# A change to a kernel

A Trainium2 kernel in raw Bass. Each change is traced through the code before it is run; then its result is given, and at the end why.

## The inputs

From the reference program:

~~~python
D_MODEL = 1024
BATCH = 1
SEQ = 512
DEPTH = 1
DEC_BATCH = 1
DEC_SEQ = 2048
PAST_LEN = 128
D_PLE = 256
RW_HEADS = 8
RW_HEAD_DIM = 64
RW_WIDTH = RW_HEADS * RW_HEAD_DIM
W_LORA = 64
A_LORA = 64
RW_CONV_COLS = 3 * RW_WIDTH + 2 * W_LORA + A_LORA
DA_HEADS = 4
DA_QK_DIM = 64
DA_V_DIM = 2 * DA_QK_DIM
DA_WIDTH = DA_HEADS * DA_V_DIM
MIX_WIDTH = RW_WIDTH + DA_WIDTH
IN_COLS = RW_CONV_COLS + RW_WIDTH + 4 * DA_WIDTH
CONV_WIDTH = 3
Q_BLOCK = 128
NORM_EPS = 1e-6
LN_X_EPS = 64e-5
KK_EPS = 1e-12
ALIBI_MAX_BIAS = 8.0
kernel_name = 'hybrid_rwkv7_diffattn_encoder'
_drawn_inputs = setup_inputs
def setup_inputs(seed: int = 0) -> dict:
    key = jax.random.key(seed)
    ks = jax.random.split(key, 32)
    f32 = jnp.float32
    def nrm(k, shape, s):
        return s * jax.random.normal(k, shape, f32)
    return {
        'x_prompt': nrm(ks[0], (BATCH, SEQ, D_MODEL), 1.0),
        'x_sample': nrm(ks[1], (DEC_BATCH, DEC_SEQ, D_MODEL), 1.0),
        'p_prompt': nrm(ks[2], (DEPTH, BATCH, SEQ, D_PLE), 1.0),
        'p_sample': nrm(ks[3], (DEPTH, DEC_BATCH, DEC_SEQ, D_PLE), 1.0),
        'norm_pre': 1.0 + nrm(ks[4], (DEPTH, D_MODEL), 0.05),
        'w_in': nrm(ks[5], (DEPTH, D_MODEL, IN_COLS), D_MODEL ** -0.5),
        'w_out': nrm(ks[6], (DEPTH, MIX_WIDTH, D_MODEL), MIX_WIDTH ** -0.5),
        'rw_conv_w': jnp.array([0.25, 1.0, 0.25], f32)[None, :, None]
                     + nrm(ks[7], (DEPTH, CONV_WIDTH, RW_CONV_COLS), 0.05),
        'rw_conv_b': nrm(ks[8], (DEPTH, RW_CONV_COLS), 0.01),
        'rw_w0': nrm(ks[9], (DEPTH, 2, RW_WIDTH), 1.0) - 0.5,
        'rw_w_up': nrm(ks[10], (DEPTH, 2, W_LORA, RW_WIDTH), 0.5 * W_LORA ** -0.5),
        'rw_a0': nrm(ks[11], (DEPTH, RW_WIDTH), 0.1),
        'rw_a_up': nrm(ks[12], (DEPTH, A_LORA, RW_WIDTH), 0.5 * A_LORA ** -0.5),
        'rw_k_k': 0.85 + nrm(ks[13], (DEPTH, RW_WIDTH), 0.05),
        'rw_k_a': 1.0 + nrm(ks[14], (DEPTH, RW_WIDTH), 0.05),
        'rw_r_k': nrm(ks[15], (DEPTH, RW_HEADS, RW_HEAD_DIM), 0.1),
        'rw_ln_g': 1.0 + nrm(ks[16], (DEPTH, RW_WIDTH), 0.05),
        'rw_ln_b': nrm(ks[17], (DEPTH, RW_WIDTH), 0.01),
        'da_q_norm': 1.0 + nrm(ks[18], (DEPTH, 2, DA_QK_DIM), 0.05),
        'da_k_norm': 1.0 + nrm(ks[19], (DEPTH, 2, DA_QK_DIM), 0.05),
        'da_lambda': nrm(ks[20], (DEPTH, 4, DA_QK_DIM), 0.1),
        'da_subln': 1.0 + nrm(ks[21], (DEPTH, DA_V_DIM), 0.05),
        'ple_proj': nrm(ks[22], (DEPTH, D_PLE, D_MODEL), D_PLE ** -0.5),
        'ple_norm': 1.0 + nrm(ks[23], (DEPTH, D_MODEL), 0.05),
        'ple_gate_w': nrm(ks[24], (DEPTH, D_MODEL, D_MODEL), D_MODEL ** -0.5),
        'ple_gate_b': nrm(ks[25], (DEPTH, D_MODEL), 0.01),
    }
def setup_inputs(seed=0):
    import zlib
    import numpy as np
    out = dict(_drawn_inputs(seed))
    spreads = {}
    factors = {'rw_conv_b': 8.0,
     'rw_a0': 3.01,
     'rw_k_k': 43.654,
     'rw_ln_g': 3.323,
     'rw_ln_b': 35.426,
     'da_q_norm': 4.342,
     'da_k_norm': 4.274,
     'da_subln': 4.184,
     'ple_norm': 2.705,
     'ple_gate_b': 35.044}
    for name, (base, spread) in spreads.items():
        noise = np.random.default_rng([zlib.crc32(name.encode()), seed]).standard_normal(out[name].shape)
        drawn = base * np.exp(spread * noise) if base else spread * noise
        out[name] = __import__('jax').numpy.asarray(drawn.astype(out[name].dtype))
    for name, factor in factors.items():
        out[name] = (out[name] * factor).astype(out[name].dtype)
    return out
~~~

## The kernel

This version passes the check below. Parts that the changes do not touch are left out, as marked.

~~~python
import concourse.bass as bass
from concourse import mybir
from contextlib import ExitStack
F32 = mybir.dt.float32
ALU = mybir.AluOpType
ACT = mybir.ActivationFunctionType
AX = mybir.AxisListType
D_MODEL = 1024
D_PLE = 256
RW_HEADS, RW_DIM = 8, 64
RW_WIDTH = RW_HEADS * RW_DIM
LORA = 64
CONV_COLS = 3 * RW_WIDTH + 3 * LORA
DA_HEADS, DA_DIM = 4, 64
DA_WIDTH = DA_HEADS * 2 * DA_DIM
IN_COLS = CONV_COLS + RW_WIDTH + 4 * DA_WIDTH
P = 128
KC = D_MODEL // P
LAM_INIT = 0.8 - 0.6
# ... lines 20 to 23 left out
class Phase:
    def __init__(self, nc, name):
        self.nc, self.name, self.ctx, self.sems = nc, name, ExitStack(), []
# ... lines 27 to 33 left out
    def sb(self, name, shape):
        return self.ctx.enter_context(self.nc.sbuf_tensor(f"{self.name}_{name}", shape, F32))
    def banks(self, name, n):
        return [self.ctx.enter_context(self.nc.psum_tensor(f"{self.name}_{name}{i}", [P, 512], F32)) for i in range(n)]
    def sem(self, name):
        self.sems.append(self.nc.alloc_semaphore(f"{self.name}_{name}"))
        return self.sems[-1]
class Steps:
    def __init__(self, eng, sem, base):
        self.eng, self.sem, self.base, self.n = eng, sem, base, 0
# ... lines 44 to 49 left out
PK_AR, PK_BK, PK_V, PK_RKK, PK_END = 0, 512, 1024, 1152, 1280
A_SLOT, R_SLOT = (0, 1), (1, 0)
DECAY_MID = 38.82
def vector_table(nc, rows, psum, eng_dma, sem, conv_w, conv_b, w0, a0, k_k, k_a, r_k):
    n = 0
    def load(dst, src):
        nonlocal n
        eng_dma.dma_start(dst, src).then_inc(sem, 16)
        n += 1
# ... lines 59 to 64 left out
    for at, v in ((T_A0, a0[0]), (T_KK, k_k[0]), (T_KA, k_a[0])):
# ... lines 66 to 68 left out
def conv_phase(nc, w, x_pair, tokens, sequences, x_d, norm_pre, w_in, ident_d, uT_d, packs, ablk, w_up, a_up, vectors, table, full):
    BT = 512
    NB = tokens // BT
    NQ = BT // P
    G = RW_WIDTH // P
    NK = NB * G
    WIN = BT + 2
    HALF = WIN // 2
    NE = 2 * (NB - 1)
    with Phase(nc, "cv") as ph:
# ... lines 79 to 85 left out
        rows = ph.sb("rows", [T_END, P])
# ... lines 87 to 90 left out
        ident = ph.sb("ident", [P, P])
# ... lines 92 to 97 left out
        win = [ph.sb(f"win{i}", [P, 3, WIN]) for i in range(2)]
# ... lines 99 to 110 left out
        ab = ph.sb("ab", [P, 2, 2, NQ, 64])
# ... lines 112 to 114 left out
        am = ph.banks("am", 2)
        s = {n: ph.sem(n) for n in (
            "const", "lora", "tab", "cleared", "setup", "w_z", "w_r", "w_k", "w_v", "w_rest", "u_rest", "prod_last", "edge_in", "x_in0", "x_in1", "x_sq", "x_mean", "x_root", "x_step", "xn",
# ... lines 118 to 123 stand in the diff
        pk_v = packs[0:G * NB * NQ].rearrange("(g b q) p n -> g b p q n", g=G, q=NQ)
        ab_v = ablk.rearrange("b (d g q h i) (s t) -> g d h b (i s) q t", d=2, h=2, g=G, q=NQ, i=2, t=64)
# ... lines 126 to 128 left out
        R, V = 0, 1
# ... lines 130 to 148 left out
        def _(sp):
# ... lines 150 to 162 left out
            def load(c):
                sp.wait_ge(s["xt_ready"], E + 2 * c - 2)
                sp.dma_start(x[c % 2][:, :], x_v[c]).then_inc(s[f"x_in{c % 2}"], 16)
# ... lines 166 to 181 left out
            def store_corners(k):
                b, g = k // G, k % G
# ... lines 184 to 190 stand in the diff
            for k in range(NK):
                if k + 5 < NT:
# ... lines 193 to 216 left out
        def _(pool):
# ... lines 218 to 249 left out
        def _(act):
# ... lines 251 to 264 left out
            def first(dst, src, m, signal):
# ... lines 266 to 280 left out
            def column(k, i):
# ... lines 282 to 292 left out
                dst = kc[k % 2][:, :] if i == 1 else vr[k % 3][:, V if i else R, :, :].rearrange("p q t -> p (q t)")
                first(dst, win[k % 2][:, i, :], 4 * i + g, "first")
            def root(k):
                act.wait_ge(s["var_ready"], k + 1)
                nc.scalar.activation(st8[:, 1, :], st8[:, 0, :], ACT.Sqrt).then_inc(s["root_ready"], 1)
            def decays(k):
# ... lines 299 to 304 left out
                at = (k % G) * NB * NQ + (k // G) * NQ + 1
# ... lines 306 to 312 left out
            def square(k):
                act.wait_ge(s["conv"], 3 * k + 2)
                if k:
                    act.wait_ge(s["ss_ready"], k)
# ... lines 317 to 325 stand in the diff
                act.wait_ge(s["x_mean"], 1)
                nc.scalar.activation(xs[0:NE, 4, 2:3], xs[0:NE, 4, 1:2], ACT.Sqrt).then_inc(s["x_root"], 1)
# ... lines 328 to 359 left out
        def _(dve):
            st = Steps(dve, s["step"], 0)
# ... lines 362 to 585 left out
            nc.tensor.transpose(stb[:, 0:T_END], rows[:, :], ident[0:T_END, 0:T_END]).then_inc(s["tr_ready"], 1)
# ... lines 587 to 610 left out
def rest_phase(nc, w_in_place, first_u, tokens, uT_d, w_in, q_gain, k_gain, ident_d, q_kT, v_tok, gates, ablk, tblk, nblk):
    NT = tokens // P
    NJ = NT // 4
    G = RW_WIDTH // P
    B = 64
    SHORT = 9
    with Phase(nc, "rs") as ph:
# ... lines 618 to 624 left out
        ident = ph.sb("ident", [P, P])
# ... lines 626 to 635 left out
        block = ph.ctx.enter_context(nc.Block())
        w_v = w_in.rearrange("(k p) n -> p k n", p=P)
        v_v = v_tok.rearrange("(b p) c -> b p c", p=P)
# ... lines 639 to 706 left out
        def _(pool):
            for j in range(NJ):
                if j >= 2:
                    pool.wait_ge(s["stored"], 256 * (j - 1))
                nc.gpsimd.memset(tt[j % 2][:, :, :], 0.0).then_inc(s["cleared"], 1)
                pool.wait_ge(s["cleared"], 2 * j + 1)
                nc.gpsimd.memset(tt[j % 2][:, :, :].rearrange("p s t -> p (s t)")[:, ::B + 1], 1.0).then_inc(s["cleared"], 1)
# ... lines 714 to 756 left out
        def _(dve):
            st = Steps(dve, s["step"], 0)
            def solve(i):
                for j, k in pieces[i] if i < len(pieces) else []:
# ... lines 761 to 776 left out
                    last = nc.vector.tensor_tensor(target, target, part, ALU.add)
# ... lines 778 to 814 left out
        def _(pe):
            def turn(t):
                pe.wait_ge(s["qkn"], t + 1)
                for i in range(2):
                    if t:
                        pe.wait_ge(s["tr_evac"], 5 * t - (1 - i))
# ... lines 821 to 827 stand in the diff
                    pe.wait_ge(s[f"u_in{b % 2}"], 16 * (b // 2) + 16 * (b % 2))
                for u in range(5):
                    n = 5 * t + u
                    w, at = (w_in_place, 512 * u) if u < 3 else (w_gates, 512 * (u - 3))
# ... lines 832 to 837 left out
                            pe.wait_ge(s["tm_dve"], 2 * ((n - 4) // 5) + (n - 4) % 5 - 2)
# ... lines 839 to 844 stand in the diff
def unit_phase(nc, tokens, packs, tblk, nblk, carry, local, kept, ident_d, full):
    G = RW_WIDTH // P
    NCH = tokens // P
    NI = G * NCH
    with Phase(nc, "un") as ph:
        ident = ph.sb("ident", [P, P])
# ... lines 851 to 875 left out
        block = ph.ctx.enter_context(nc.Block())
# ... lines 877 to 888 left out
        def _(sp):
# ... lines 890 to 892 left out
            def load(n):
                par = n % 3
                sp.dma_start(pk[par][:, :], packs[n]).then_inc(s[f"in{par}"], 16)
                for i in range(2):
                    r = slice(64 * i, 64 * i + 64)
                    sp.dma_start(tt[par][r, :, 64 * i:64 * i + 64], t_v[n][i]).then_inc(s[f"in{par}"], 16)
                    sp.dma_start(tf[par][r, :, :], n_v[n][i][:, 2 * i:2 * i + 2, :]).then_inc(s[f"in{par}"], 16)
# ... lines 900 to 1035 left out
        def _(pe):
# ... lines 1037 to 1099 left out
            def outputs(n, par):
# ... lines 1101 to 1106 left out
                V = [vz[par][:, 64 + 64 * h:128 + 64 * h] for h in range(2)]
                for d in range(2):
                    at = 384 + 64 * d
# ... lines 1110 to 1126 left out
            def body(n, j, par, more):
# ... lines 1128 to 1134 left out
                applied(n, par)
                if more:
# ... lines 1137 to 1143 stand in the diff
        cb = [ph.sb(f"cb{i}", [P, 2, 256]) for i in range(4)]
        ysum = ph.sb("ysum", [P, NCH, G * P])
# ... lines 1146 to 1152 stand in the diff
        local_v = local.rearrange("(g c) p k n -> c k p g n", g=G)
        steps = [(i, first, t, (t, 2 * first + count - 1 - t), t - first >= count // 2)
# ... lines 1155 to 1160 left out
        def _(sp):
            for i, first, t, chunk, last in steps:
                if t >= 4:
# ... lines 1164 to 1169 stand in the diff
                i, first, t, chunk, last = step
                if not last:
                    for c in chunk:
                        act.dma_start(ysum[:, c, :].rearrange("p (g t) -> p g t", t=P), local_v[c][0]).then_inc(loaded[c], 16)
            for step in steps[0:3]:
                local_in(step)
            for i, first, t, chunk, last in steps:
                if t + 3 < NCH:
                    act.wait_ge(s["h_ready"], t + 1)
                    local_in(steps[t + 3])
                if last:
                    act.wait_ge(s["y_evac"], 2 * t + 2)
                    for c in chunk:
                        act.dma_start(y[c], ysum[:, c, :]).then_inc(s["stored"], 16)
            act.wait_ge(s["stored"], 16 * NCH)
        @block.vector
        def _(dve):
            for i, first, t, chunk, last in steps:
                if t == first:
                    if i:
                        dve.wait_ge(s["h_evac"], t + i)
                    nc.vector.memset(H[t % 2][:, :, :], 0.0).then_inc(s["h_evac"], 1)
                dve.wait_ge(s["h_ready"], t + 1)
                new, update = H[1 - t % 2], hb[t % 2][:, :].rearrange("p (u c) -> p u c", c=64)
                nc.vector.tensor_tensor(new[:, ::G, :], update[:, ::G, :], cb[t % 4][:, :, 192:256], ALU.add)
                for d in range(2):
                    ins = nc.vector.tensor_tensor(new[:, G * d + 1:G * d + G, :], update[:, G * d + 1:G * d + G, :],
                                                  kept[:, chunk[d]::NCH, d, 192:256], ALU.add)
                ins.then_inc(s["h_evac"], 1)
                dve.wait_ge(s["y_ready"], t + 1)
                if last:
                    dve.wait_ge(s["y_evac"], 2 * t)
                for d in range(2):
# ... lines 1203 to 1208 stand in the diff
                pe.wait_ge(s[f"carry{t % 4}"], 32 * (t // 4) + 32)
                pe.wait_ge(s["h_evac"], t + i + 1)
                old = H[t % 2]
                units = [(d, g, h) for d in range(2) for g in range(G) for h in range(2)]
                for d, g, h in units:
                    hs, u = slice(64 * h, 64 * h + 64), G * d + g
                    ins = nc.tensor.matmul(hb[t % 2][hs, 64 * u:64 * u + 64], carry_at(t, chunk, hs, d, g, P, P + 64), old[hs, u, :], start=True, stop=True)
                ins.then_inc(s["h_ready"], 1)
                if t >= 2:
                    pe.wait_ge(s["y_evac"], 2 * t - 2)
                for d, g, h in units:
# ... lines 1220 to 1226 stand in the diff
    NG = S // W
    GP = 2 * NG
# ... lines 1229 to 1238 stand in the diff
        attT = [ph.sb(f"attT{i}", [P, count, P]) for i in range(2)]
        o = [ph.sb(f"o{i}", [P, DA_WIDTH]) for i in range(2)]
        mx = ph.sb("mx", [P, 2, 2, 2])
        nm = ph.sb("nm", [P, 2, 2])
# ... lines 1243 to 1263 stand in the diff
        def ahead(n, j, par, h, more, d):
            if h + d < HD:
                return n, j, par, h + d
            return (n + 1, j + par, 1 - par, h + d - HD) if more else None
        def tiles(eng, body):
# ... lines 1269 to 1271 left out
                    body(j * 2 + 1, j, 1, True)
            body(count - 2, count // 2 - 1, 0, True)
# ... lines 1274 to 1294 stand in the diff
                    sp.wait_ge(s["sc_ready"], n * (4 * GP) + 4 * GP)
                    load_q(n + 2, par)
                sp.wait_ge(s["pv_evac"], n * 4 + 6)
                sp.dma_start(o_v[n], o[par][:, :]).then_inc(s[f"stored{par}"], 16)
# ... lines 1299 to 1316 stand in the diff
                act.wait_ge(s["nm_ready"], n * 8 + 2 * h + m + 1)
                t = scores_of(h, m)
                nc.scalar.activation(t[:, :], t[:, :], ACT.Exp, bias=nm[:, h % 2, m:m + 1],
                                     accum_out=rs[:, h % 2, m:m + 1]).then_inc(s["exp_done"], 1)
            act.wait_ge(s["wide1"], 1)
# ... lines 1322 to 1327 stand in the diff
                    if h == 0 and more:
                        distances(n + 1, 1 - par)
                    act.wait_ge(s["pv_ready"], n * 4 + h + 1)
                    for k in range(NB):
                        act.wait_ge(s["tp_ready"], n * (4 * NB) + NB * h + k + 1 + 4 * NB)
                        nc.scalar.copy(attT[h % 2][:, 4 * k:4 * k + 4, :].rearrange("p c q -> p (c q)"), tb[(k if NB > 1 else h) % 2][:, :]).then_inc(s["tp_evac"], 1)
# ... lines 1334 to 1339 left out
                    if h == 0:
                        act.wait_ge(s[f"stored{par}"], j * 16 + 16)
                    nc.scalar.activation(o[par][:, h * P:(h + 1) * P], pb[h % 2][:, 0:P], ACT.Copy, scale=ri[:, h % 2, 0:1]).then_inc(s["pv_evac"], 1)
            tiles(act, body)
# ... lines 1344 to 1362 stand in the diff
                    dve.wait_ge(s["att_done"], n * 4 + h - 1)
                dve.wait_ge(s["nd_ready"], n + 1)
                dve.wait_ge(s["tp_ready"], n * (4 * NB) + NB * h + NB)
                base = n * (4 * GP) + GP * h
# ... lines 1367 to 1375 left out
                    nc.vector.tensor_scalar(nm[:, i, m:m + 1], mx[:, i, m, 0:1], mx[:, i, m, NG - 1:NG], -1.0, ALU.max, ALU.mult).then_inc(s["nm_ready"], 1)
            def combine(n, h):
                i = h % 2
                dve.wait_ge(s["exp_done"], n * 8 + 2 * h + 2)
                nc.vector.reciprocal(ri[:, i, :], rs[:, i, :]).then_inc(s["att_step"], 1)
                dve.wait_ge(s["att_step"], n * 8 + 2 * h + 1)
                nc.vector.scalar_tensor_tensor(cf[:, i:i + 1], rs[:, i, 0:1], ri[:, i, 1:2], nlam[:, :], ALU.mult, ALU.mult).then_inc(s["att_step"], 1)
                dve.wait_ge(s["att_step"], n * 8 + 2 * h + 2)
# ... lines 1384 to 1389 stand in the diff
                    two = ahead(n, j, par, h, more, 2)
# ... lines 1391 to 1401 stand in the diff
                    pe.wait_ge(s[f"q{par}"], j * 16 + 16)
                if 0 in ks:
                    pe.wait_ge(s[f"k{h}"], 16)
                for k in ks:
                    for c in range(W // 512):
                        at = k * W + c * 512
                        for m in range(2):
                            rows = slice(64 * m, 64 * m + 64)
# ... lines 1410 to 1417 left out
            def body(n, j, par, more):
                for h in range(HD):
# ... lines 1420 to 1431 left out
                    for c in range(count):
                        last = nc.tensor.matmul(pb[h % 2][:, 0:P], attT[h % 2][:, c, :], v[:, c, h * P:(h + 1) * P], start=(c == 0), stop=(c == count - 1))
                    last.then_inc(s["pv_ready"], 1)
# ... lines 1435 to 1441 stand in the diff
    ln_g_d, ln_b_d, subln_d, ple_norm_d, gate_b_d = rows
    with Phase(nc, "fn") as ph:
# ... lines 1444 to 1458 stand in the diff
        mix = ph.sb("mix", [P, D_MODEL])
        mixT, hT, pT = ph.sb("mixT", [P, KC, P]), ph.sb("hT", [P, KC, P]), ph.sb("pT", [P, 2, P])
# ... lines 1461 to 1466 left out
        tr = ph.banks("tr", 2)
        hb = ph.banks("hb", 2)
# ... lines 1469 to 1476 stand in the diff
        o_v = o_tok.rearrange("(c p) n -> c p n", p=P)
        w_v = [w.rearrange("(k p) n -> p k n", p=P) for w in (w_out, gate_w, ple_proj)]
# ... lines 1479 to 1485 left out
        def _(sp):
            def load(n, par):
# ... lines 1488 to 1504 stand in the diff
                    sp.wait_ge(s["tr_ready"], n * 6 + 5)
                    load(n + 2, par)
                sp.wait_ge(s["out_ready"], n + 1)
                sp.dma_start(out_t[n], out[par][:, :]).then_inc(s[f"stored{par}"], 16)
            tiles(sp, body)
            for par in range(2):
                sp.wait_ge(s[f"stored{par}"], NT * 8 + 16)
        @block.scalar
        def _(act):
            act.sem_inc(s["tr_evac"], 1)
            def y_evac(n, q, bank):
                act.wait_ge(s["tr_ready"], q + 1)
# ... lines 1517 to 1524 stand in the diff
                nc.scalar.activation(junk[:, 0, :], yy[:, :], ACT.Square).then_inc(s["sq_done"], 1)
                act.wait_ge(s["var"], n + 1)
                nc.scalar.activation(st12[:, 2, :], st12[:, 1, :], ACT.Sqrt).then_inc(s["root"], 1)
            def evac(q, bank, dst, width=512):
                act.wait_ge(s["tr_ready"], q + 1)
                nc.scalar.copy(dst.rearrange("p k t -> p (k t)"), tr[bank][:, 0:width]).then_inc(s["tr_evac"], 1)
            def body(n, j, par, more):
# ... lines 1532 to 1548 left out
                if more2:
                    y_evac(n + 2, q + 5, 1 - one)
                    mix_stats(n + 2, j + 1, par)
# ... lines 1552 to 1563 stand in the diff
            for n, c in (("mixed", 1), ("en_done", 1), ("z_ready", 1), ("h_ready", 0), ("stored0", 16), ("stored1", 16)):
                if c:
                    dve.sem_inc(s[n], c)
            dve.wait_ge(s["rows"], 3 * 16)
            nc.vector.tensor_scalar(subln[:, 0:P], subln[:, 0:P], 0.5 * (1.0 - LAM_INIT), None, ALU.mult).then_inc(s["scaled"], 1)
            dve.wait_ge(s["scaled"], 1)
            nc.vector.tensor_copy(subln[:, P:512].rearrange("p (h c) -> p h c", h=3), subln[:, 0:P].unsqueeze(1).broadcast_to([P, 3, P])).then_inc(s["scaled"], 1)
            dve.wait_ge(s["scaled"], 2)
            PER = 13
            def per_head(v, heads):
# ... lines 1574 to 1586 stand in the diff
                tt(per_head(yy[:, :], 8), per_head(yy[:, :], 8), wide(st12[:, 0, 0:8], 8), ALU.subtract).then_inc(s["centred"], 1)
                dve.wait_ge(s["sq_done"], n * 2 + 1)
                st.step(nc.vector.tensor_reduce(st12[:, 0, 8:12], per_head(junk[:, 1, :], 4), AX.X, ALU.add))
                dve.wait_ge(s["sq_done"], n * 2 + 2)
# ... lines 1591 to 1602 left out
                nc.vector.scalar_tensor_tensor(mix[:, 0:512], yy[:, :], 0.5, gt[par][:, 0, :], ALU.mult, ALU.mult).then_inc(s["mixed"], 1)
# ... lines 1604 to 1608 left out
                    nc.vector.tensor_tensor(h[par][:, c], hb[i][:, :], x[par][:, c], ALU.add).then_inc(s["h_ready"], 1)
            def body(n, j, par, more):
# ... lines 1611 to 1633 left out
                nc.vector.scalar_tensor_tensor(zz[:, :], zz[:, :], 1.0, en[:, :], ALU.add, ALU.mult).then_inc(s["tail"], 1)
                dve.wait_ge(s[f"stored{par}"], j * 16 + 16)
# ... lines 1636 to 1651 stand in the diff
                    last = nc.tensor.transpose(tr[bank][:, k * P:(k + 1) * P], src, ident[:, :])
                last.then_inc(s["tr_ready"], 1)
            def product(banks, lhsT, w, kc, signal, each=True):
                for i in range(2):
                    for k in range(kc):
                        last = nc.tensor.matmul(banks[i][:, :], lhsT[:, k, :], w[:, k, i * HALF:(i + 1) * HALF], start=(k == 0), stop=(k == kc - 1))
# ... lines 1658 to 1665 stand in the diff
                transposes(q, bank, [mix[:, c] for c in cols[0:4]])
                transposes(q + 1, 1 - bank, [mix[:, c] for c in cols[4:8]])
            def body(n, j, par, more):
# ... lines 1669 to 1685 left out
                if more2:
                    y_in(j + 1, par, q + 5, 1 - one)
                pe.wait_ge(s["wg"], 16)
# ... lines 1689 to 1701 stand in the diff
          "rw_k_a", "rw_r_k", "rw_ln_g", "rw_ln_b", "da_q_norm", "da_k_norm", "da_lambda", "da_subln", "ple_proj", "ple_norm",
          "ple_gate_w", "ple_gate_b", "ident"]
def hybrid_encoder(nc, a, out, sequences):
    tokens = a["x"].shape[0]
    G = RW_WIDTH // P
    NI = G * (tokens // P)
# ... lines 1708 to 1710 left out
    q_kT = scratch("q_kT", (2 * DA_WIDTH, tokens))
    v_tok = scratch("v_tok", (tokens, DA_WIDTH))
    gates = [scratch(f"gate{i}", (tokens, 512)) for i in range(2)]
# ... lines 1714 to 1717 left out
    carry = scratch("carry", (tokens // P, P, 2, 256))
    local = scratch("local", (NI, P, 2, P))
    y = scratch("y", (tokens // P, P, RW_WIDTH))
    o_tok = scratch("o_tok", (tokens, DA_WIDTH))
    with ExitStack() as ctx:
# ... lines 1723 to 1726 left out
        x_pair = stage.enter_context(nc.sbuf_tensor("x_pair", [P, 2 * D_MODEL], F32))
        conv_phase(nc, w, x_pair, tokens, sequences, a["x"], a["norm_pre"], a["w_in"][0], a["ident"], uT_d, packs, ablk, a["rw_w_up"], a["rw_a_up"],
# ... lines 1729 to 1743 stand in the diff
    from concourse.bass_utils import run_bass_kernel_spmd
    nc = bacc.Bacc("TRN2", target_bir_lowering=False, num_devices=1)
# ... lines 1746 to 1758 left out
~~~

## The check

Each version is built for the chip and then run in the instruction-level simulator with its race detector on. The run must end, and the outputs must be finite and agree with the reference within bounds. A version can fail by a data race, a semaphore race, a deadlock, NaN or inf, wrong values, a read of memory that it has not written, or a refusal by the build. The simulator fills memory that was never written with NaN and refuses most reads of bytes that still belong to an earlier tile.

## Change 1, to the kernel above

~~~diff
--- before.py
+++ after.py
@@ -118,6 +118,7 @@
             "xt_ready", "xt_evac", "edge_ready", "u_ready", "u_stored", "pj_ready", "pj_evac", "zfirst", "zconv", "tz", "first", "conv", "lg_ready", "th_ready",
             "sq_ready", "ss_ready", "var_ready", "root_ready", "rb_ready", "tr_ready", "table_ready", "scanned", "exp_done", "packed", "prod", "am_ready", "am_evac",
             "pk_stored", "ab_stored", "step")}
+        ab_last = win[NK % 2][:, 0:2, 0:512].rearrange("p d (h q t) -> p d h q t", h=2, q=NQ)
         block = ph.ctx.enter_context(nc.Block())
         x_v = x_d.rearrange("(c p) d -> c p d", p=P)
         w_v = w_in.rearrange("(k p) n -> p k n", p=P)
@@ -184,7 +185,8 @@
                 sp.wait_ge(s["am_evac"], 2 * k + 2)
                 for d in range(2):
                     for h in range(2):
-                        sp.dma_start(ab_v[g][d][h][b], ab[:, d, h, :, :]).then_inc(s["ab_stored"], 16)
+                        src = ab[:, d, h, :, :] if k < NK - 1 else ab_last[:, d, h, :, :]
+                        sp.dma_start(ab_v[g][d][h][b], src).then_inc(s["ab_stored"], 16)
             def store_u(b):
                 sp.wait_ge(s["u_ready"], b + 1)
                 sp.dma_start(uT_d[b], uT[b % 2][:, :, 1:BT + 1]).then_inc(s["u_stored"], 16)
@@ -317,9 +319,9 @@
                 nc.scalar.activation(sq[:, :], kc[k % 2][:, :], ACT.Square, scale=nkk[:, k % G:k % G + 1]).then_inc(s["sq_ready"], 1)
             def corner(k, h):
                 act.wait_ge(s["am_ready"], k + 1)
-                if k:
+                if k and k < NK - 1:
                     act.wait_ge(s["ab_stored"], 64 * k)
-                nc.scalar.copy(ab[:, :, h, :, :], am[h][:, :].rearrange("p (d q t) -> p d q t", d=2, q=NQ)).then_inc(s["am_evac"], 1)
+                nc.scalar.copy((ab if k < NK - 1 else ab_last)[:, :, h, :, :], am[h][:, :].rearrange("p (d q t) -> p d q t", d=2, q=NQ)).then_inc(s["am_evac"], 1)
             if NE:
                 act.wait_ge(s["edge_in"], 16 * (NB - 1))
                 nc.scalar.activation(junk[0:NE, :], edge_x[0:NE, :], ACT.Square, accum_out=xs[0:NE, 4, 0:1]).then_inc(s["x_sq"], 1)
@@ -821,7 +823,6 @@
                     for h in range(4):
                         last = nc.tensor.transpose(tr[i][:, h * P:(h + 1) * P], qk[t % 2][:, (4 * i + h) * P:(4 * i + h + 1) * P], ident[:, :])
                     last.then_inc(s["tr_ready"], 1)
-            pe.wait_ge(s["const"], 96)
             for t in range(NT):
                 b, half = t // 2, slice(t % 2 * P, t % 2 * P + P)
                 if t % 2 == 0 and b:
@@ -839,6 +840,8 @@
                     for k in range(KC):
                         last = nc.tensor.matmul(tm[n % 4][:, :], uT[b % 2][:, k, half], w[:, k, at:at + 512], start=(k == 0), stop=(k == KC - 1))
                     last.then_inc(s["tm_ready"], 1)
+                if t == 1:
+                    pe.wait_ge(s["const"], 96)
                 if t:
                     turn(t - 1)
             turn(NT - 1)
@@ -1137,7 +1140,7 @@
                     inner(m, pm)
                 outputs(n, par)
             chunks(pe, body)
-def chain_phase(nc, tokens, sequences, carry, local, kept, y):
+def chain_phase(nc, tokens, sequences, carry, local, kept, y, following, ident, ident_d):
     G = RW_WIDTH // P
     NCH = tokens // P
     with Phase(nc, "ch") as ph:
@@ -1146,7 +1149,7 @@
         H = [ph.sb(f"H{i}", [P, 2 * G, 64]) for i in range(2)]
         hb = ph.banks("hb", 2)
         yb = ph.banks("yb", 4)
-        s = {n: ph.sem(n) for n in ("carry0", "carry1", "carry2", "carry3", "h_ready", "h_evac", "y_ready", "y_evac", "stored")}
+        s = {n: ph.sem(n) for n in ("carry0", "carry1", "carry2", "carry3", "h_ready", "h_evac", "y_ready", "y_evac", "stored", "ident")}
         loaded = [ph.sem(f"local{c}") for c in range(NCH)]
         block = ph.ctx.enter_context(nc.Block())
         carry_v = carry.rearrange("c p d n -> c d p n")
@@ -1164,6 +1167,13 @@
                     sp.wait_ge(s["y_evac"], 2 * t - 6)
                 for d in range(2):
                     sp.dma_start(cb[t % 4][:, d, :], carry_v[chunk[d]][d]).then_inc(s[f"carry{t % 4}"], 16)
+            sp.dma_start(ident[:, :], ident_d).then_inc(s["ident"], 16)
+            following.load(sp)
+            sp.wait_ge(s["ident"], 16)
+            following.landed(sp)
+        @block.gpsimd
+        def _(pool):
+            following.places()
         @block.scalar
         def _(act):
             def local_in(step):
@@ -1203,6 +1213,7 @@
                     c = chunk[d]
                     dve.wait_ge(loaded[c], 16)
                     nc.vector.tensor_tensor(ysum[:, c, :], yb[2 * (t % 2) + d][:, :], ysum[:, c, :], ALU.add).then_inc(s["y_evac"], 1)
+            following.distances(dve)
         @block.tensor
         def _(pe):
             for i, first, t, chunk, last in steps:
@@ -1220,7 +1231,52 @@
                     hs, ys = slice(64 * h, 64 * h + 64), slice(64 - 64 * h, 128 - 64 * h)
                     ins = nc.tensor.matmul(yb[2 * (t % 2) + d][ys, P * g:P * g + P], old[hs, G * d + g, :], carry_at(t, chunk, hs, d, g, 0, P), start=True, stop=True)
                 ins.then_inc(s["y_ready"], 1)
-def attention_phase(nc, name, first, count, q_kT, v_tok, o_tok, lam_d, ident_d):
+class Ahead:
+    def __init__(self, nc, ctx, name, first, count, q_kT, v_tok):
+        t0, S, HD = first * P, count * P, DA_HEADS
+        self.nc, self.S = nc, S
+        self.kT, self.v, self.q0, self.wide = [ctx.enter_context(nc.sbuf_tensor(f"{name}_{n}", shape, F32)) for n, shape in (
+            ("kT", [P, HD, S]), ("v", [P, count, DA_WIDTH]), ("qz0", [P, HD, P]), ("wide", [P, 2 * S - P]))]
+        self.s = {n: nc.alloc_semaphore(f"{name}_{n}") for n in ("k0", "k1", "k2", "k3", "v0", "v1", "v2", "v3", "q0", "wide0", "wide1")}
+        self.q_v = q_kT[0:DA_WIDTH, t0:t0 + S].rearrange("(h r) (c t) -> c r h t", r=P, t=P)
+        self.k_v = q_kT[DA_WIDTH:2 * DA_WIDTH, t0:t0 + S].rearrange("(h r) t -> r h t", r=P)
+        self.v_v = v_tok[t0:t0 + S].rearrange("(c p) n -> p c n", p=P)
+    def load(self, sp):
+        sp.dma_start(self.q0[:, :, :], self.q_v[0]).then_inc(self.s["q0"], 16)
+        for h in range(DA_HEADS):
+            sp.dma_start(self.kT[:, h, :], self.k_v[:, h, :]).then_inc(self.s[f"k{h}"], 16)
+        for h in range(DA_HEADS):
+            sp.dma_start(self.v[:, :, h * P:(h + 1) * P], self.v_v[:, :, h * P:(h + 1) * P]).then_inc(self.s[f"v{h}"], 16)
+    def landed(self, sp):
+        for n in ("q0", "k0", "k1", "k2", "k3", "v0", "v1", "v2", "v3"):
+            sp.wait_ge(self.s[n], 16)
+    def places(self):
+        self.nc.gpsimd.iota(self.wide[:, :], pattern=[[-1, 2 * self.S - P]], base=self.S - P, channel_multiplier=1,
+                            allow_small_or_imprecise_dtypes=True).then_inc(self.s["wide0"], 1)
+    def distances(self, dve):
+        dve.wait_ge(self.s["wide0"], 1)
+        self.nc.vector.scalar_tensor_tensor(self.wide[:, :], self.wide[:, :], -1.0, self.wide[:, :], ALU.mult, ALU.min).then_inc(self.s["wide1"], 1)
+class OutputAhead:
+    def __init__(self, nc, ctx, y, o_tok, local, gates, rows):
+        G = RW_WIDTH // P
+        self.yb, self.o, self.bonus, self.gt, self.ln_g, self.ln_b, self.subln = [ctx.enter_context(nc.sbuf_tensor(f"fn_{n}", shape, F32)) for n, shape in (
+            ("yb0", [P, 512]), ("o0", [P, 512]), ("bonus0", [P, G, P]), ("gt0", [P, 2, 512]), ("ln_g", [P, 512]), ("ln_b", [P, 512]), ("subln", [P, 512]))]
+        self.s = {n: nc.alloc_semaphore(f"fn_{n}") for n in ("in0", "rows")}
+        ln_g_d, ln_b_d, subln_d = rows[0:3]
+        self.mixed_from = ((self.yb[:, :], y[0]), (self.o[:, :], o_tok.rearrange("(c p) n -> c p n", p=P)[0]),
+                           (self.bonus[:, :, :], local.rearrange("(g c) p k n -> c k p g n", g=G)[0][1]),
+                           (self.gt[:, 0, :], gates[0].rearrange("(c p) n -> c p n", p=P)[0]), (self.gt[:, 1, :], gates[1].rearrange("(c p) n -> c p n", p=P)[0]))
+        self.row_from = ((self.ln_g[:, :], ln_g_d.broadcast_to([P, 512])), (self.ln_b[:, :], ln_b_d.broadcast_to([P, 512])),
+                         (self.subln[:, 0:P], subln_d.broadcast_to([P, P])))
+    def load(self, sp):
+        for dst, src in self.mixed_from:
+            sp.dma_start(dst, src).then_inc(self.s["in0"], 16)
+        for dst, src in self.row_from:
+            sp.dma_start(dst, src).then_inc(self.s["rows"], 16)
+    def landed(self, sp):
+        sp.wait_ge(self.s["in0"], 80)
+        sp.wait_ge(self.s["rows"], 48)
+def attention_phase(nc, name, first, count, q_kT, o_tok, lam_d, ident, here, following, output):
     S = count * P
     NB = S // 512
     W = min(S, 1024)
@@ -1229,10 +1285,8 @@
     t0 = first * P
     HD = DA_HEADS
     with Phase(nc, name) as ph:
-        kT = ph.sb("kT", [P, HD, S])
-        v = ph.sb("v", [P, count, DA_WIDTH])
-        qz = [ph.sb(f"qz{i}", [P, HD, P]) for i in range(2)]
-        wide = ph.sb("wide", [P, 2 * S - P])
+        kT, v, wide = here.kT, here.v, here.wide
+        qz = [here.q0, ph.sb("qz1", [P, HD, P])]
         nd = [ph.sb(f"nd{i}", [P, S]) for i in range(2)]
         sc0 = [ph.sb(f"sca{i}", [P, S]) for i in range(4)]
         sc1 = [ph.sb(f"scb{i}", [P, S]) for i in range(2)]
@@ -1243,21 +1297,19 @@
         rs = ph.sb("rs", [P, 2, 2])
         ri = ph.sb("ri", [P, 2, 2])
         cf = ph.sb("cf", [P, 2])
-        ident = ph.sb("ident", [P, P])
         lv = ph.sb("lv", [P, 4, DA_DIM])
-        lp = ph.sb("lp", [P, 2, DA_DIM])
         ls = ph.sb("ls", [P, 4])
         nlam = ph.sb("nlam", [P, 1])
         gb = [ph.ctx.enter_context(nc.psum_tensor(f"{name}_g{i}", [P, W], F32)) for i in range(2)]
         tb = ph.banks("tb", 2)
         pb = ph.banks("pb", 2)
         s = {n: ph.sem(n) for n in (
-            "const", "k0", "k1", "k2", "k3", "v0", "v1", "v2", "v3", "lam", "lam_exp", "wide0", "wide1", "q0", "q1", "sc_ready", "red", "nm_ready", "exp_done", "att_step", "att_done",
+            "const", "lam", "lam_exp", "q1", "sc_ready", "red", "nm_ready", "exp_done", "att_step", "att_done",
             "tp_ready", "tp_evac", "pv_ready", "pv_evac", "nd_ready", "stored0", "stored1", "passed")}
+        s.update(here.s)
+        ph.sems.extend(here.s.values())
         block = ph.ctx.enter_context(nc.Block())
-        q_v = q_kT[0:DA_WIDTH, t0:t0 + S].rearrange("(h r) (c t) -> c r h t", r=P, t=P)
-        k_v = q_kT[DA_WIDTH:2 * DA_WIDTH, t0:t0 + S].rearrange("(h r) t -> r h t", r=P)
-        v_v = v_tok[t0:t0 + S].rearrange("(c p) n -> p c n", p=P)
+        q_v = here.q_v
         o_v = o_tok[t0:t0 + S].rearrange("(c p) n -> c p n", p=P)
         def scores_of(h, m):
             return sc0[h] if m == 0 else sc1[h % 2]
@@ -1274,21 +1326,11 @@
             body(count - 1, count // 2 - 1, 1, False)
         @block.sync
         def _(sp):
-            sp.dma_start(ident[:, :], ident_d).then_inc(s["const"], 16)
             sp.dma_start(lv[:, :, :].rearrange("p a d -> p (a d)"), lam_d.rearrange("o a d -> o (a d)").broadcast_to([P, 4 * DA_DIM])).then_inc(s["const"], 16)
             def load_q(n, par):
                 sp.dma_start(qz[par][:, :, :], q_v[n]).then_inc(s[f"q{par}"], 16)
-            load_q(0, 0)
-            def load_k(h):
-                sp.dma_start(kT[:, h, :], k_v[:, h, :]).then_inc(s[f"k{h}"], 16)
-            def load_v(h):
-                sp.dma_start(v[:, :, h * P:(h + 1) * P], v_v[:, :, h * P:(h + 1) * P]).then_inc(s[f"v{h}"], 16)
-            for h in range(3):
-                load_k(h)
-            load_v(0)
-            load_k(3)
-            for h in range(1, HD):
-                load_v(h)
+            if following:
+                following.load(sp)
             load_q(1, 1)
             def body(n, j, par, more):
                 if more and not (isinstance(n, int) and n + 2 >= count):
@@ -1299,18 +1341,21 @@
             tiles(sp, body)
             for par in range(2):
                 sp.wait_ge(s[f"stored{par}"], count * 8 + 16)
+            if output:
+                output.load(sp)
+                output.landed(sp)
+            if following:
+                following.landed(sp)
         @block.gpsimd
         def _(pool):
-            nc.gpsimd.iota(wide[:, :], pattern=[[-1, 2 * S - P]], base=S - P, channel_multiplier=1,
-                           allow_small_or_imprecise_dtypes=True).then_inc(s["wide0"], 1)
+            if following:
+                following.places()
         @block.scalar
         def _(act):
             act.sem_inc(s["tp_evac"], 2)
             act.sem_inc(s["pv_evac"], 2)
             for i in range(2):
                 act.sem_inc(s[f"stored{i}"], 16)
-            act.wait_ge(s["lam"], 3)
-            nc.scalar.activation(ls[:, 2:4], ls[:, 0:2], ACT.Exp).then_inc(s["lam_exp"], 1)
             def distances(n, par):
                 nc.scalar.copy(nd[par][:, :], wide[:, bass.ds(n * -P + (count - 1) * P, S)]).then_inc(s["nd_ready"], 1)
             def exp(n, j, par, h, m):
@@ -1322,6 +1367,8 @@
             distances(0, 0)
             exp(0, 0, 0, 0, 0)
             exp(0, 0, 0, 0, 1)
+            act.wait_ge(s["lam"], 3)
+            nc.scalar.activation(ls[:, 2:4], ls[:, 0:2], ACT.Exp).then_inc(s["lam_exp"], 1)
             exp(0, 0, 0, 1, 0)
             def body(n, j, par, more):
                 for h in range(HD):
@@ -1344,19 +1391,6 @@
         @block.vector
         def _(dve):
             dve.sem_inc(s["red"], 2)
-            dve.wait_ge(s["const"], 32)
-            nc.vector.tensor_tensor(lp[:, :, :], lv[:, 0:4:2, :], lv[:, 1:4:2, :], ALU.mult).then_inc(s["lam"], 1)
-            dve.wait_ge(s["lam"], 1)
-            nc.vector.tensor_reduce(ls[:, 0:2], lp[:, :, :], AX.X, ALU.add).then_inc(s["lam"], 1)
-            dve.wait_ge(s["wide0"], 1)
-            nc.vector.scalar_tensor_tensor(wide[:, :], wide[:, :], -1.0, wide[:, :], ALU.mult, ALU.min).then_inc(s["wide1"], 1)
-            dve.wait_ge(s["lam"], 2)
-            dve.sem_inc(s["lam"], 1)
-            dve.wait_ge(s["lam_exp"], 1)
-            nc.vector.tensor_tensor(nlam[:, :], ls[:, 3:4], ls[:, 2:3], ALU.subtract).then_inc(s["lam"], 1)
-            dve.wait_ge(s["lam"], 4)
-            nc.vector.tensor_scalar(nlam[:, :], nlam[:, :], -LAM_INIT, None, ALU.add).then_inc(s["lam"], 1)
-            dve.wait_ge(s["lam"], 5)
             def reduce(n, j, par, h, again=True):
                 i = h % 2
                 if again:
@@ -1384,6 +1418,17 @@
                 nc.vector.scalar_tensor_tensor(sc0[h][:, :], sc1[i][:, :], cf[:, i:i + 1], sc0[h][:, :], ALU.mult, ALU.add).then_inc(s["att_done"], 1)
             reduce(0, 0, 0, 0, False)
             reduce(0, 0, 0, 1, False)
+            dve.wait_ge(s["const"], 16)
+            nc.vector.tensor_tensor(lv[:, 0:4:2, :], lv[:, 0:4:2, :], lv[:, 1:4:2, :], ALU.mult).then_inc(s["lam"], 1)
+            dve.wait_ge(s["lam"], 1)
+            nc.vector.tensor_reduce(ls[:, 0:2], lv[:, 0:4:2, :], AX.X, ALU.add).then_inc(s["lam"], 1)
+            dve.wait_ge(s["lam"], 2)
+            dve.sem_inc(s["lam"], 1)
+            dve.wait_ge(s["lam_exp"], 1)
+            nc.vector.tensor_tensor(nlam[:, :], ls[:, 3:4], ls[:, 2:3], ALU.subtract).then_inc(s["lam"], 1)
+            dve.wait_ge(s["lam"], 4)
+            nc.vector.tensor_scalar(nlam[:, :], nlam[:, :], -LAM_INIT, None, ALU.add).then_inc(s["lam"], 1)
+            dve.wait_ge(s["lam"], 5)
             def body(n, j, par, more):
                 for h in range(HD):
                     combine(n, h)
@@ -1391,11 +1436,12 @@
                     if two:
                         reduce(*two)
             tiles(dve, body)
+            if following:
+                following.distances(dve)
         @block.tensor
         def _(pe):
             pe.sem_inc(s["tp_ready"], 4 * NB)
             pe.sem_inc(s["pv_ready"], 2)
-            pe.wait_ge(s["const"], 32)
             def scores(n, j, par, h, ks):
                 base = n * (4 * GP) + GP * h
                 if h == 0 and 0 in ks:
@@ -1435,7 +1481,7 @@
                     if three:
                         scores(*three, [0])
             tiles(pe, body)
-def output_phase(nc, tokens, x_t, p_t, y, local, gates, o_tok, out_t, w_out, ple_proj, gate_w, rows, ident_d):
+def output_phase(nc, tokens, x_t, p_t, y, local, gates, o_tok, out_t, w_out, ple_proj, gate_w, rows, ident, here):
     G = RW_WIDTH // P
     NT = tokens // P
     HALF = D_MODEL // 2
@@ -1444,15 +1490,14 @@
         wo = ph.sb("wo", [P, KC, D_MODEL])
         wg = ph.sb("wg", [P, KC, D_MODEL])
         wp = ph.sb("wp", [P, 2, D_MODEL])
-        ident = ph.sb("ident", [P, P])
-        ln_g, ln_b, subln = ph.sb("ln_g", [P, 512]), ph.sb("ln_b", [P, 512]), ph.sb("subln", [P, 512])
+        ln_g, ln_b, subln = here.ln_g, here.ln_b, here.subln
         ple_norm, gate_b = ph.sb("ple_norm", [P, D_MODEL]), ph.sb("gate_b", [P, D_MODEL])
         x = [ph.sb(f"x{i}", [P, D_MODEL]) for i in range(2)]
         p = [ph.sb(f"p{i}", [P, D_PLE]) for i in range(2)]
-        yb = [ph.sb(f"yb{i}", [P, 512]) for i in range(2)]
-        bonus = [ph.sb(f"bonus{i}", [P, G, P]) for i in range(2)]
-        gt = [ph.sb(f"gt{i}", [P, 2, 512]) for i in range(2)]
-        o = [ph.sb(f"o{i}", [P, 512]) for i in range(2)]
+        yb = [here.yb, ph.sb("yb1", [P, 512])]
+        bonus = [here.bonus, ph.sb("bonus1", [P, G, P])]
+        gt = [here.gt, ph.sb("gt1", [P, 2, 512])]
+        o = [here.o, ph.sb("o1", [P, 512])]
         yy = ph.sb("yy", [P, 512])
         junk = ph.sb("junk", [P, 2, 512])
         st12 = ph.sb("st12", [P, 4, 12])
@@ -1469,8 +1514,10 @@
         eb = ph.banks("eb", 2)
         gb = ph.banks("gb", 2)
         s = {n: ph.sem(n) for n in (
-            "ident", "wo", "wp", "wg", "rows", "late_rows", "scaled", "in0", "in1", "centred", "sq_done", "var", "root", "mixed", "tr_ready", "tr_evac", "h_mm", "h_ready",
+            "wo0", "wo1", "wp", "wg", "late_rows", "scaled", "in1", "centred", "sq_done", "var", "root", "mixed", "tr_ready", "tr_evac", "h_mm", "h_ready",
             "e_mm", "e_sq", "e_var", "e_root", "en_done", "g_mm", "z_ready", "th_ready", "out_ready", "stored0", "stored1", "step", "tail")}
+        s.update(here.s)
+        ph.sems.extend(here.s.values())
         block = ph.ctx.enter_context(nc.Block())
         bonus_v = local.rearrange("(g c) p k n -> c k p g n", g=G)
         g_v = [g.rearrange("(c p) n -> c p n", p=P) for g in gates]
@@ -1488,17 +1535,15 @@
                 for dst, src in ((yb[par][:, :], y[n]), (o[par][:, :], o_v[n]), (bonus[par][:, :, :], bonus_v[n][1]),
                                  (gt[par][:, 0, :], g_v[0][n]), (gt[par][:, 1, :], g_v[1][n]), (x[par][:, :], x_t[n]), (p[par][:, :], p_t[n])):
                     sp.dma_start(dst, src).then_inc(s[f"in{par}"], 16)
-            sp.dma_start(ident[:, :], ident_d).then_inc(s["ident"], 16)
-            load(0, 0)
-            sp.dma_start(subln[:, 0:P], subln_d.broadcast_to([P, P])).then_inc(s["rows"], 16)
-            for dst, src in ((ln_g, ln_g_d), (ln_b, ln_b_d)):
-                sp.dma_start(dst[:, :], src.broadcast_to([P, 512])).then_inc(s["rows"], 16)
-            sp.dma_start(wo[:, :, :], w_v[0]).then_inc(s["wo"], 16)
+            sp.dma_start(wo[:, :, 0:HALF], w_v[0][:, :, 0:HALF]).then_inc(s["wo0"], 16)
+            load(1, 1)
+            sp.dma_start(wo[:, :, HALF:D_MODEL], w_v[0][:, :, HALF:D_MODEL]).then_inc(s["wo1"], 16)
+            for dst, src in ((x[0][:, :], x_t[0]), (p[0][:, :], p_t[0])):
+                sp.dma_start(dst, src).then_inc(s["in0"], 16)
             sp.dma_start(wp[:, :, :], w_v[2]).then_inc(s["wp"], 16)
             for dst, src in ((ple_norm, ple_norm_d), (gate_b, gate_b_d)):
                 sp.dma_start(dst[:, :], src.broadcast_to([P, D_MODEL])).then_inc(s["late_rows"], 16)
             sp.dma_start(wg[:, :, :], w_v[1]).then_inc(s["wg"], 16)
-            load(1, 1)
             def body(n, j, par, more):
                 if more and not (isinstance(n, int) and n + 2 >= NT):
                     sp.wait_ge(s["h_ready"], n * 2 + 2)
@@ -1517,8 +1562,8 @@
                 act.wait_ge(s["mixed"], n + 1)
                 nc.scalar.copy(yy[:, :].rearrange("p (g h c) -> p g h c", g=G, h=2)[:, :, ::-1, :],
                                tr[bank][:, :].rearrange("p (g h c) -> p g h c", g=G, h=2)).then_inc(s["tr_evac"], 1)
-            def mix_stats(n, j, par):
-                act.wait_ge(s[f"in{par}"], j * 112 + 112)
+            def mix_stats(n, j, par, loads=7):
+                act.wait_ge(s[f"in{par}"], j * 112 + 16 * loads)
                 act.wait_ge(s["mixed"], n + 1)
                 nc.scalar.activation(junk[:, 1, :], o[par][:, :], ACT.Square).then_inc(s["sq_done"], 1)
                 act.wait_ge(s["centred"], n + 1)
@@ -1552,12 +1597,12 @@
                 act.wait_ge(s["z_ready"], n + 2)
                 nc.scalar.activation(zz[:, :], zz[:, :], ACT.Tanh, scale=0.5).then_inc(s["th_ready"], 1)
             y_evac(0, 0, 0)
-            mix_stats(0, 0, 0)
+            mix_stats(0, 0, 0, 5)
             evac(1, 1, mixT[:, 0:4, :])
             evac(2, 0, mixT[:, 4:8, :])
-            evac(3, 1, pT[:, :, :], 256)
-            y_evac(1, 4, 0)
+            y_evac(1, 3, 1)
             mix_stats(1, 0, 1)
+            evac(4, 0, pT[:, :, :], 256)
             tiles(act, body)
         @block.vector
         def _(dve):
@@ -1574,13 +1619,13 @@
                 return v.rearrange("p (h c) -> p h c", h=heads)
             def wide(v, heads):
                 return v.unsqueeze(2).broadcast_to([P, heads, 512 // heads])
-            def mixing(n, j, par, q):
+            def mixing(n, j, par, q, loads=7):
                 st = Steps(dve, s["step"], n * PER)
                 tt, ts = nc.vector.tensor_tensor, nc.vector.tensor_scalar
                 def then(ins):
                     st.step(ins)
                     st.settle()
-                dve.wait_ge(s[f"in{par}"], j * 112 + 112)
+                dve.wait_ge(s[f"in{par}"], j * 112 + 16 * loads)
                 dve.wait_ge(s["tr_evac"], q + 2)
                 then(nc.vector.tensor_reduce(st12[:, 0, 0:8], per_head(yy[:, :], 8), AX.X, ALU.add))
                 then(ts(st12[:, 0, 0:8], st12[:, 0, 0:8], 1.0 / 64, None, ALU.mult))
@@ -1636,16 +1681,16 @@
                 dve.wait_ge(s["tail"], n * 5 + 5)
                 nc.vector.scalar_tensor_tensor(out[par][:, :], zz[:, :], 0.5, h[par][:, :], ALU.mult, ALU.add).then_inc(s["out_ready"], 1)
                 dve.wait_ge(s["out_ready"], n + 1)
-            st = mixing(0, 0, 0, 0)
+            st = mixing(0, 0, 0, 0, 5)
             assert st.n == PER, st.n
+            dve.wait_ge(s["tr_ready"], 3)
+            mixing(1, 0, 1, 3)
+            dve.wait_ge(s["in0"], 112)
             residual(0, 0)
-            dve.wait_ge(s["tr_ready"], 3)
-            mixing(1, 0, 1, 4)
             dve.wait_ge(s["late_rows"], 32)
             tiles(dve, body)
         @block.tensor
         def _(pe):
-            pe.wait_ge(s["ident"], 16)
             def transposes(q, bank, sources):
                 pe.wait_ge(s["tr_evac"], q)
                 for k, src in enumerate(sources):
@@ -1658,8 +1703,8 @@
                     if each or i:
                         last.then_inc(s[signal], 1)
             cols = [slice(k * P, (k + 1) * P) for k in range(KC)]
-            def y_in(j, par, q, bank):
-                pe.wait_ge(s[f"in{par}"], j * 112 + 112)
+            def y_in(j, par, q, bank, loads=7):
+                pe.wait_ge(s[f"in{par}"], j * 112 + 16 * loads)
                 transposes(q, bank, [yb[par][:, c] for c in cols[0:4]])
             def mix_in(n, q, bank):
                 pe.wait_ge(s["mixed"], n + 2)
@@ -1689,13 +1734,18 @@
                 pe.wait_ge(s["z_ready"], n + 1)
                 pe.wait_ge(s["tr_evac"], after + 3)
                 product(gb, hT, wg, KC, "g_mm")
-            y_in(0, 0, 0, 0)
+            y_in(0, 0, 0, 0, 5)
             mix_in(0, 1, 1)
-            transposes(3, 1, [p[0][:, c] for c in cols[0:2]])
-            pe.wait_ge(s["wo"], 16)
             pe.wait_ge(s["tr_evac"], 4)
-            product(hb, mixT, wo, KC, "h_mm")
-            y_in(0, 1, 4, 0)
+            for i in range(2):
+                pe.wait_ge(s[f"wo{i}"], 16)
+                for k in range(KC):
+                    last = nc.tensor.matmul(hb[i][:, :], mixT[:, k, :], wo[:, k, i * HALF:(i + 1) * HALF], start=(k == 0), stop=(k == KC - 1))
+                last.then_inc(s["h_mm"], 1)
+                if i == 0:
+                    y_in(0, 1, 3, 1)
+            pe.wait_ge(s["in0"], 112)
+            transposes(4, 0, [p[0][:, c] for c in cols[0:2]])
             pe.wait_ge(s["wp"], 16)
             tiles(pe, body)
 PARAMS = ["x", "p", "norm_pre", "w_in", "w_out", "rw_conv_w", "rw_conv_b", "rw_w0", "rw_w_up", "rw_a0", "rw_a_up", "rw_k_k",
@@ -1729,15 +1779,21 @@
                    [a[n] for n in ("rw_conv_w", "rw_conv_b", "rw_w0", "rw_a0", "rw_k_k", "rw_k_a", "rw_r_k")], table, full)
         rest_phase(nc, w, x_pair, tokens, uT_d, a["w_in"][0], a["da_q_norm"], a["da_k_norm"], a["ident"], q_kT, v_tok, gates, ablk, tblk, nblk)
         stage.close()
+        ident = ctx.enter_context(nc.sbuf_tensor("ident", [P, P], F32))
+        ahead = Ahead(nc, ctx, "at0", *sequences[0], q_kT, v_tok)
         with ExitStack() as pair:
             kept = pair.enter_context(nc.sbuf_tensor("kept", [P, NI - tokens // P, 2, 256], F32))
             unit_phase(nc, tokens, packs, tblk, nblk, carry, local, kept, a["ident"], full)
-            chain_phase(nc, tokens, sequences, carry, local, kept, y)
-        for i, (first, count) in enumerate(sequences):
-            attention_phase(nc, f"at{i}", first, count, q_kT, v_tok, o_tok, a["da_lambda"], a["ident"])
+            chain_phase(nc, tokens, sequences, carry, local, kept, y, ahead, ident, a["ident"])
+        rows = [a[n] for n in ("rw_ln_g", "rw_ln_b", "da_subln", "ple_norm", "ple_gate_b")]
+        output = OutputAhead(nc, ctx, y, o_tok, local, gates, rows)
+        with ExitStack() as late:
+            for i, (first, count) in enumerate(sequences):
+                here, ahead = ahead, Ahead(nc, late, f"at{i + 1}", *sequences[i + 1], q_kT, v_tok) if i + 1 < len(sequences) else None
+                attention_phase(nc, f"at{i}", first, count, q_kT, o_tok, a["da_lambda"], ident, here, ahead, None if ahead else output)
         output_phase(nc, tokens, a["x"].rearrange("(c p) d -> c p d", p=P), a["p"].rearrange("(c p) d -> c p d", p=P), y, local, gates,
                      o_tok, out.rearrange("(c p) d -> c p d", p=P), a["w_out"][0], a["ple_proj"][0], a["ple_gate_w"][0],
-                     [a[n] for n in ("rw_ln_g", "rw_ln_b", "da_subln", "ple_norm", "ple_gate_b")], a["ident"])
+                     rows, ident, output)
 def kernel(**inputs):
     import numpy as np
     import concourse.bacc as bacc
~~~

### Trace

1. The hunks in order, with tokens = 2560 (sequences taken as 4 and 16 chunks), NK = 20.
 - conv: adds `ab_last`, a view of `win[0]`; the last corner and its stores use it.
 - rest: `pe.wait_ge(s["const"], 96)` moves from before the loop to t == 1.
 - chain: adds `ident`, `following.load`, places, distances, and the semaphore "ident".
 - New classes `Ahead` (kT, v, qz0, wide, 11 semaphores) and `OutputAhead` (seven buffers, in0 and rows).
 - attention: loads and waits removed, lambda block moved, `lp` dropped.
 - output: `wo` split, prologue reordered, wait of 80 on in0.
 - driver: new lifetimes.

2. conv view. `win` is [P,3,514]; `[:, 0:2, 0:512]` splits as h=2, q=4, t=64, product 512, matching `ab[:, d, h]`. k = 18 reads win[0] and k = 19 reads win[1]; no k = 20 exists. Could a k = 18 read of win[0] still be open at corner(19)? Corner waits `am_ready` 20, which needs the products of k = 19, downstream of conv 18. The stores wait `am_evac` 2·19+2 = 40, and `ab_stored` still totals 64·20. The DVE conv lines are left out. Dropping `ab_stored` 1216 at k = 19 matters only for `ab`, which is not written then. No conflict appears.

3. rest. Products at t = 0 and 1 read uT[0], `w_in_place` and `w_gates`. uT[0] comes through `first_u`, and no u_in wait exists for b = 0. The first read of the constant `ident` is turn(0), issued at t == 1 after the moved wait. Is `w_gates` covered by "const"? The waits in lines 832 to 837 are left out; nothing printed shows it to be.

4. chain. SP issues the ident load, q0, k0..3 and v0..3, then waits for 16 on each. q_kT and v_tok were written in an earlier phase. POOL iota raises wide0; DVE waits wide0 = 1, then updates `wide` in place with both inputs at partition 0. wide1 becomes 1 and is waited for by ACT in at0. ident is landed before the phase ends, so removing `const` 32 on PE in attention loses nothing for ident; lv is a DVE operand, covered by the new `const` 16 (one DMA).

5. attention start-up. DVE runs reduce(0,h=0) and reduce(0,h=1) with no att_done wait, then lambda. ACT runs distances (nd_ready 1), two exps of h = 0 (nm_ready 1 and 2), then waits lam 3. Can they wait on each other? The reduces need nd_ready, sc_ready and tp_ready (4·NB preset), none behind ACT's lam wait. DVE then gives lam 1, 2, and by sem_inc 3; ACT raises lam_exp; DVE gives 4 and 5. No cycle. The finished nlam is first read in combine, after lam 5.

6. In-place lv. `lv[:, 0:4:2]` is both input and output of tensor_tensor at identical addresses; the Trainium skill gives that op no two-port mode, so the split-half hazard does not arise. The reduce waits lam 1. Values are unchanged from `lp`.

7. q0 counts. PE waits `q{par}` at j·16+16: the chain supplied 16 for j = 0, and load_q(2,0) adds the next 16 after sc_ready. `ph.sems.extend(here.s.values())` hands the shared semaphores to the phase. at1's own set is separate while at0 runs. In the driver, `here, ahead = ahead, Ahead(...)` evaluates the right side first, so at0 gets the old object.

8. Space during at1, in bytes.
 - Phase: qz1 2048, nd 16384, sc0 32768, sc1 16384, attT 16384, o 4096, lv 1024, seven small ones at 32 each = 224; sum 89312.
 - Ahead 1: 32768+32768+2048+15872 = 83456.
 - Ahead 0: 8192+8192+2048+3584 = 22016.
 - ident 512; OutputAhead 16384.
 - Total 211680. The Trainium skill's SBUF page gives 224 − 16, about 208 KiB, leaving about 1,200. Anything else living in `ctx` (such as `full`, allocation left out) must fit in about 1,200. The `decays` index runs to about 80 entries, so a per-chunk column would be a few hundred bytes. It fits on the printed lines, narrowly.
 - Chain: kept 122880, ysum 40960, cb 8192, H 4096, plus 22528 = 198656, which fits.

9. OutputAhead. Loading starts after every at1 store has landed: stored is 16·8+16 per parity, the preset 16 included. y, local and gates come from earlier phases. in0 reaches 80 (five DMAs) and rows 48, both landed before the output phase. There x and p add 32 to reach 112. The wait for 80 is met before any later increment, so no partial count can satisfy it. load(2,0) needs h_ready 2, which follows DVE's in0 112 wait.

10. output prologue. PE: q0 y(0) bank 0, q1 and q2 mix, tr_evac 4 (preset 1 plus three), product half 0, q3 y(1) bank 1 needing tr_evac 3, half 1, q4 p(0) bank 0 needing tr_evac 4. tr_ready ends at 5 as before, and h_mm at 2. ACT: y_evac(0), evac 1 and 2, y_evac(1,3,1), mix_stats(1), evac(4,0,pT). Bank and index agree on both sides.

11. DVE: mixing(0), tr_ready 3 protects mix, then mixing(1,…,3) waits tr_evac 3+2 = 5, which is y_evac(1). Then in0 112 and residual(0,0). ACT's mix_stats(1) needs centred from mixing(1), which does not need residual. No cycle. Body q = 5 on bank 1 follows index 4 on bank 0 as before.

12. Does PE read pT too early? pT is now evacuated at index 4, tr_evac 6, instead of index 3, tr_evac 5. The body's wait before the `wp` product is in lines 1669 to 1685, left out. The transposes at q = 5 and 6 wait 5 and 6, so an e product behind them is safe; one in front with a wait of 5 would race. The printed lines do not decide. SP's overwrite of p[0] waits tr_ready 5, which does include index 4 now.

13. Split wo: each half has its own semaphore and both are waited for before use. The SBUF name "ident" repeats an input's name in PARAMS; how the builder treats that is not shown.

14. Weighing: every printed count closes. The riskiest new access is the pT read after the swap, with tr_evac 6 reached by transposes at q = 6; next comes the margin of about 1,200 bytes. No certain fault follows from the printed lines, so a pass is forecast, with a race on pT the likeliest alternative.

Verdict before the run: it passes the check (chance of passing: 73 in 100).

### Result

The version passed the check.

## Why change 1 passed

A near version failed with a semaphore race:

~~~text
SemaphoreRace: PE (I-25483) waits for semaphore $124 fn_wo >= 16, which can be met by SP (I-24826) (incremented it to 16) and also by SP (I-24834) (incremented it to 32): on hardware the wait may pass after either.
~~~

From that version to this one:

~~~diff
--- before.py
+++ after.py
@@ -1515,5 +1515,5 @@
         gb = ph.banks("gb", 2)
         s = {n: ph.sem(n) for n in (
-            "wo", "wp", "wg", "late_rows", "scaled", "in1", "centred", "sq_done", "var", "root", "mixed", "tr_ready", "tr_evac", "h_mm", "h_ready",
+            "wo0", "wo1", "wp", "wg", "late_rows", "scaled", "in1", "centred", "sq_done", "var", "root", "mixed", "tr_ready", "tr_evac", "h_mm", "h_ready",
             "e_mm", "e_sq", "e_var", "e_root", "en_done", "g_mm", "z_ready", "th_ready", "out_ready", "stored0", "stored1", "step", "tail")}
         s.update(here.s)
@@ -1536,7 +1536,7 @@
                                  (gt[par][:, 0, :], g_v[0][n]), (gt[par][:, 1, :], g_v[1][n]), (x[par][:, :], x_t[n]), (p[par][:, :], p_t[n])):
                     sp.dma_start(dst, src).then_inc(s[f"in{par}"], 16)
-            sp.dma_start(wo[:, :, 0:HALF], w_v[0][:, :, 0:HALF]).then_inc(s["wo"], 16)
+            sp.dma_start(wo[:, :, 0:HALF], w_v[0][:, :, 0:HALF]).then_inc(s["wo0"], 16)
             load(1, 1)
-            sp.dma_start(wo[:, :, HALF:D_MODEL], w_v[0][:, :, HALF:D_MODEL]).then_inc(s["wo"], 16)
+            sp.dma_start(wo[:, :, HALF:D_MODEL], w_v[0][:, :, HALF:D_MODEL]).then_inc(s["wo1"], 16)
             for dst, src in ((x[0][:, :], x_t[0]), (p[0][:, :], p_t[0])):
                 sp.dma_start(dst, src).then_inc(s["in0"], 16)
@@ -1739,5 +1739,5 @@
             pe.wait_ge(s["tr_evac"], 4)
             for i in range(2):
-                pe.wait_ge(s["wo"], 16 * i + 16)
+                pe.wait_ge(s[f"wo{i}"], 16)
                 for k in range(KC):
                     last = nc.tensor.matmul(hb[i][:, :], mixT[:, k, :], wo[:, k, i * HALF:(i + 1) * HALF], start=(k == 0), stop=(k == KC - 1))
~~~

The easiest place to break is the split of the `wo` load. The first half goes out, then `load(1, 1)` with seven DMAs, then the second half, and nothing makes SP pause between the halves. PE wants to start on half 0 while half 1 is still in flight. It can do so because each half has its own semaphore: `.then_inc(s["wo0"], 16)` and `.then_inc(s["wo1"], 16)`, met by `pe.wait_ge(s[f"wo{i}"], 16)`. Only one DMA can raise each count, so 16 means that half has landed.

The near version put both halves on `wo` and waited for `16 * i + 16`. Its message says that the wait for `fn_wo >= 16` can be met by SP I-24826 and also by I-24834. These are likely the two half loads: the ids differ by eight, which fits seven DMAs between them.

The rule, a wait that different increments can meet, comes from the message. The Trainium skill's DMA page supports it: two DMAs in flight on one semaphore can fill a count before the first has fully landed, since their engines finish independently. On a chip half 0 of `wo` could then be read before it had landed (not run).

Another shared count, `in0`, is safe because `sp.wait_ge(self.s["in0"], 80)` holds before the `x` and `p` loads add to it.

The trace in hindsight. The forecast was right. Step 13 decided the point that the near version's run tests ("each half has its own semaphore"); step 9 closed the similar risk on `in0`, where 5 DMAs give 80 and two more give 112. Step 8's total recounts to 211680, with about 1,200 left of about 212,800.

Steps 2, 3 and 12 rest partly on left-out lines: the conv work, the weights' waits, and the wait before the `wp` product. Step 8 guesses the size of what else stays allocated and leaves the unit phase unsummed. The pass settles, for the checker, the order of the `pT` read, the space and the `w_gates` coverage.

To carry over. When one load is split into two DMAs so that a consumer can start after the first, check that each part has its own semaphore, or that the first part's full count is waited for before the second is issued; without such a wait, rising thresholds on one shared semaphore do not tell the two apart.
